# A change to a kernel

A Trainium2 kernel in Tile. Each change is traced through the code before it is run; then its result is given, and at the end why.

## The inputs

From the reference program:

~~~python
D_MODEL = 1024
BATCH = 1
SEQ = 256
DEPTH = 2
GRID_W = 64
CTX_LEN = 256
HEAD_DIM = 64
ROPE_BASE = 10000.0
RMS_EPS = 1e-6
GLA_HEADS = 4
GLA_DK = 32
GLA_DV = 64
GLA_LR = 16
GLA_NORMALIZER = 16.0
GLA_CHUNK = 64
DIFF_HEADS = 4
DIFF_HD = 64
DIFF_QB = 128
NA_HEADS = 4
NA_HD = 64
WIN_R = 8
WIN_C = 16
GLA_QK = GLA_HEADS * GLA_DK
GLA_V = GLA_HEADS * GLA_DV
DIFF_QK = DIFF_HEADS * 2 * DIFF_HD
DIFF_V = DIFF_HEADS * 2 * DIFF_HD
NA_W = NA_HEADS * NA_HD
MIX_WIDTH = GLA_V + DIFF_V + NA_W
IN_NAMES = ('gq', 'gk', 'gv', 'gg', 'gdf', 'gdb', 'dq', 'dk', 'dv', 'nq', 'nk', 'nv')
IN_SIZES = (GLA_QK, GLA_QK, GLA_V, GLA_V, GLA_LR, GLA_LR, DIFF_QK, DIFF_QK, DIFF_V, NA_W, NA_W, NA_W)
IN_COLS = sum(IN_SIZES)
FFN_DENSE = 2816
N_EXPERTS = 8
TOP_K = 2
FFN_EXPERT = 3584
N_DENSE = (DEPTH + 1) // 2
N_MOE = DEPTH // 2
kernel_name = 'hymba_gla_diff_natten_moe_prefix_dit'
_drawn_inputs = setup_inputs
def setup_inputs(seed: int = 0) -> dict:
    key = jax.random.key(seed)
    ks = jax.random.split(key, 24)
    f32 = jnp.float32
    nrm = lambda k, shape, s: jax.random.normal(k, shape, f32) * s
    D = D_MODEL
    return {
        'x': nrm(ks[0], (BATCH, SEQ, D), 1.0),
        'c': nrm(ks[1], (BATCH, D), 1.0),
        'ctx': nrm(ks[2], (BATCH, CTX_LEN, D), 1.0),
        'c_ctx': nrm(ks[3], (D,), 1.0),
        'w_mod': nrm(ks[4], (DEPTH, D, 6 * D), 0.5 * D ** -0.5),
        'b_mod': nrm(ks[5], (DEPTH, 6 * D), 0.01),
        'g_norm1': 1.0 + nrm(ks[6], (DEPTH, D), 0.1),
        'g_norm2': 1.0 + nrm(ks[7], (DEPTH, D), 0.1),
        'w_in': nrm(ks[8], (DEPTH, D, IN_COLS), D ** -0.5),
        'gla_w_dec_up': nrm(ks[9], (DEPTH, 2, GLA_LR, GLA_QK), GLA_LR ** -0.5),
        'gla_b_dec': nrm(ks[10], (DEPTH, 2, GLA_QK), 0.1),
        'gla_g_norm': 1.0 + nrm(ks[11], (DEPTH, GLA_DV), 0.1),
        'diff_lambda': nrm(ks[12], (DEPTH, 4, DIFF_HD), 0.1),
        'diff_g_norm': 1.0 + nrm(ks[13], (DEPTH, 2 * DIFF_HD), 0.1),
        'na_rpb': nrm(ks[14], (DEPTH, NA_HEADS, 2 * WIN_R - 1, 2 * WIN_C - 1), 0.1),
        'w_out': nrm(ks[15], (DEPTH, MIX_WIDTH, D), MIX_WIDTH ** -0.5),
        'w_ffn_gate': nrm(ks[16], (N_DENSE, D, FFN_DENSE), D ** -0.5),
        'w_ffn_up': nrm(ks[17], (N_DENSE, D, FFN_DENSE), D ** -0.5),
        'w_ffn_down': nrm(ks[18], (N_DENSE, FFN_DENSE, D), FFN_DENSE ** -0.5),
        'w_router': nrm(ks[19], (N_MOE, D, N_EXPERTS), D ** -0.5),
        'w_moe_gate': nrm(ks[20], (N_MOE, N_EXPERTS, D, FFN_EXPERT), D ** -0.5),
        'w_moe_up': nrm(ks[21], (N_MOE, N_EXPERTS, D, FFN_EXPERT), D ** -0.5),
        'w_moe_down': nrm(ks[22], (N_MOE, N_EXPERTS, FFN_EXPERT, D), FFN_EXPERT ** -0.5),
        'g_final': 1.0 + nrm(ks[23], (D,), 0.1),
    }
def setup_inputs(seed=0):
    import zlib
    import numpy as np
    out = dict(_drawn_inputs(seed))
    spreads = {}
    factors = {'b_mod': 3.014,
     'gla_b_dec': 6.884,
     'gla_g_norm': 3.104,
     'diff_lambda': 4.234,
     'na_rpb': 33.234}
    for name, (base, spread) in spreads.items():
        noise = np.random.default_rng([zlib.crc32(name.encode()), seed]).standard_normal(out[name].shape)
        drawn = base * np.exp(spread * noise) if base else spread * noise
        out[name] = __import__('jax').numpy.asarray(drawn.astype(out[name].dtype))
    for name, factor in factors.items():
        out[name] = (out[name] * factor).astype(out[name].dtype)
    return out
~~~

## The kernel

This version passes the check below. Parts that the changes do not touch are left out, as marked.

~~~python
import math
from contextlib import ExitStack
import numpy as np
import concourse.bass as bass
import concourse.tile as tile
from concourse import mybir
from concourse.bass import ds, ts
from concourse.masks import make_identity
from concourse._compat import with_exitstack
F32 = mybir.dt.float32
F32R = mybir.dt.float32r
U32 = mybir.dt.uint32
# ... lines 13 to 16 left out
PSUM = bass.MemoryType.PSUM
P = 128
D = 1024
KD = 8
NL = 256
NT = 512
FD = 2816
FE = 3584
NE = 8
# ... lines 26 to 29 left out
NBIG = 4
CAPS = [P] * NBIG + [P // 2] * (NE - NBIG)
LN_EXP = "natural_log_exp_and_others"
# ... lines 33 to 73 left out
    same = (p[:, None] // 64) == (p[None, :] // 64)
# ... lines 75 to 77 left out
def hybrid_backbone_kernel(
# ... lines 79 to 81 left out
    w_router, wm_g, wm_u, wm_d, g_final, k_tab, k_mask, out,
):
# ... lines 84 to 91 left out
    const = ctx.enter_context(tc.tile_pool(name="const", bufs=1))
# ... lines 93 to 98 left out
    res = ctx.enter_context(tc.tile_pool(name="res", bufs=1))
    xT = res.tile([P, KD, NT], F32, name="xT")
    vT = const.tile([P, 2, P], F32, name="vT")
    modT = [const.tile([P, 48, 2], F32, name=f"modT{l}") for l in range(2)]
    Sz = const.tile([P, KD, 32], F32, name="Sz")
    nc.gpsimd.memset(Sz, 0.0)
    big = ExitStack()
    wk = big.enter_context(tc.tile_pool(name="wk", bufs=2))
    hp = big.enter_context(tc.tile_pool(name="hp", bufs=1))
    wp = big.enter_context(tc.tile_pool(name="wp", bufs=2))
    pmm = big.enter_context(tc.tile_pool(name="pmm", bufs=2, space=PSUM))
    ptp = big.enter_context(tc.tile_pool(name="ptp", bufs=2, space=PSUM))
    psc = big.enter_context(tc.tile_pool(name="psc", bufs=4, space=PSUM))
    def tmp(name):
        return wk.tile([P, 512], F32, tag="t", name=name, bufs=8)
    def bank(pool, name):
        return pool.tile([P, 512], F32, tag="b", name=name)
    def load_w(dram, kk, n):
        w32 = wp.tile([P, 2048], F32, tag="w32", name="w32", bufs=3)
        wh = wp.tile([P, 2048], F32R, tag="wh", name="wh", bufs=2)
        wl = wp.tile([P, 2048], F32R, tag="wl", name="wl", bufs=2)
        m = kk * n
        with tc.high_priority(offset=PRI):
            nc.sync.dma_start(w32[:, :m].rearrange("p (k n) -> p k n", n=n), dram)
            act(wh[:, :m], w32[:, :m], AF.Copy)
            tt(wl[:, :m], w32[:, :m], f32(wh[:, :m]), ALU.subtract)
        return (wh[:, :m].rearrange("p (k n) -> p k n", n=n),
                wl[:, :m].rearrange("p (k n) -> p k n", n=n))
    def mm3(ps, stat, mov, first, last):
        (sh, sl), (mh, ml) = stat, mov
        mm(ps, lhsT=sh, rhs=mh, start=first, stop=False)
        mm(ps, lhsT=sh, rhs=ml, start=False, stop=False)
        mm(ps, lhsT=sl, rhs=mh, start=False, stop=last)
    nc.scalar.preload_act_table_set(LN_EXP)
# ... lines 133 to 147 left out
    sp = sps.enter_context(tc.tile_pool(name="sp", bufs=14))
    xld = []
    for t in range(4):
        xld.append(sp.tile([P, D], F32, tag="ld", name="xld"))
        nc.sync.dma_start(xld[t], (x if t < 2 else ctxt)[0, (t % 2) * P:(t % 2) * P + P, :])
    ssq0 = const.tile([P, 4], F32, name="ssq0")
    for t in range(4):
        jk = wp.tile([P, 1024], F32, tag="wmod", name="sqj", bufs=2)
# ... lines 156 to 161 left out
    act(ssq0, ssq0, AF.Ln, bias=eps_t, scale=1.0 / D)
# ... lines 163 to 172 left out
    gfT = vT[:, 0, 56:64]
# ... lines 174 to 180 left out
    def mod_finish(l, c0, ps, n):
        row = tmp("mrow")
        act(row[:, :n], ps[:, :n], AF.Copy)
        pt = bank(ptp, "ptmod")
# ... lines 185 to 187 left out
        mt = modT[l][:, c0 // P:c0 // P + nq, :]
        nc.vector.reduce_sum(mt, pt[:, :n].rearrange("p (q g s) -> p q s g", g=4, s=32)[:, :, 0:2, :], axis=AX.X)
        tt(mt, mt, bmT[l][:, c0 // P:c0 // P + nq].unsqueeze(2).to_broadcast([P, nq, 2]), ALU.add)
    def mod_cols(l, c0, n, pool=None):
        ps = bank(psc, "psmod")
        for k0 in (0, 4):
            if pool:
                w32 = pool.tile([P, D], F32, tag="ld", name="wmod0")
            else:
                w32 = wp.tile([P, 1024], F32, tag="wmod", name="wmod", bufs=2)
# ... lines 198 to 204 left out
    Amod = const.tile([P, 2, 2, KD, 2], F32, name="Amod")
    def make_A(l, n, ks=(0, 2, 4, 6)):
        g = (g1T if n == 0 else g2T)[l]
        o = 8 if n == 0 else 32
        for k in ks:
            a = Amod[:, l, n, k:k + 2]
            nc.vector.tensor_scalar_add(a, modT[l][:, o + k:o + k + 2, :], 1.0)
            tt(a, a, g[:, k:k + 2].unsqueeze(2).to_broadcast([P, 2, 2]), ALU.mult)
    def sumsq(acc, k, W):
# ... lines 214 to 216 left out
        if k == KD - 1:
# ... lines 218 to 220 left out
    def norm_rstd(acc, W):
        ps = bank(psc, "psn")
# ... lines 223 to 225 left out
        act(r[:, :W], ps[:, :W], AF.Ln, bias=eps_t, scale=1.0 / D)
        act(r[:, :W], r[:, :W], AF.Exp, scale=-0.5)
        return r
    def h_tiles():
        return (hp.tile([P, KD, NT], F32R, tag="hH", name="hH"),
                hp.tile([P, KD, NT], F32R, tag="hL", name="hL"))
    def norm_mod(l, n, r, W, h, ks=range(KD)):
        hH, hL = h
        o = 0 if n == 0 else 24
        for k in ks:
            t = tmp("nt")
            for s in range(W // NL):
                cs = slice(s * NL, s * NL + NL)
                sh = modT[l][:, o + k, s:s + 1]
# ... lines 240 to 256 left out
    class FirstProj:
        def __init__(self, l, W):
            self.l, self.W = l, W
        def load(self):
            g32 = tmp("g32")[:, :256]
            g = wk.tile([P, 512], F32R, tag="t", name="gdw", bufs=8)
# ... lines 263 to 266 left out
            self.ws = [(gv[:, 0], gv[:, 1]), load_w(win(self.l, C_GQ, 256), KD, 256)]
            self.ps = [bank(psc, "psp"), bank(pmm, "psp"), bank(pmm, "psp")]
        def load_v(self):
            self.wv = load_w(win(self.l, C_GV, 256), KD, 256)
        def run(self, h, ks):
            for k in ks:
                for i, (w, m0, mw, wc) in enumerate(((self.ws[0], 0, 32, NT), (self.ws[1], 0, P, self.W), (self.ws[1], P, P, NT))):
                    mm3(self.ps[i][:mw, :wc], (w[0][:, k, m0:m0 + mw], w[1][:, k, m0:m0 + mw]),
                        (h[0][:, k, :wc], h[1][:, k, :wc]), k == 0, k == KD - 1)
# ... lines 276 to 278 left out
    def proj_T(l, h, c0, ncols, W, dsts, rev=False, scale=None):
        hH, hL = h
        for b0 in range(0, ncols, 256):
            n = min(256, ncols - b0)
            w = load_w(win(l, c0 + b0, n), KD, n)
            for m0 in range(0, n, P):
# ... lines 285 to 287 left out
                for k in range(KD):
                    mm3(ps[:mw, :wcols], (w[0][:, k, m0:m0 + mw], w[1][:, k, m0:m0 + mw]),
                        (hH[:, k, :wcols], hL[:, k, :wcols]), k == 0, k == KD - 1)
# ... lines 291 to 297 left out
    def proj_tok(l, h, c0, ncols, tiles, dst, w0=None):
        hH, hL = h
        for b0 in range(0, ncols, 256):
            w = w0 or load_w(win(l, c0 + b0, 256), KD, 256)
            for t in tiles:
                ps = bank(pmm, "psq")
                for k in range(KD):
                    mm3(ps[:, :256], (hH[:, k, t * P:(t + 1) * P], hL[:, k, t * P:(t + 1) * P]),
                        (w[0][:, k, :], w[1][:, k, :]), k == 0, k == KD - 1)
                copy_bal(dst[:, t, b0:b0 + 256], ps[:, :256])
    def gla(l, h, fp, gqk, gv, gg, qdt, kit, stl, fill):
# ... lines 309 to 336 left out
        for d in range(2):
# ... lines 338 to 347 left out
            cum = tmp("gc")
# ... lines 349 to 377 left out
            S = None
            st = {}
            us = {}
            for tp in ((2, 0) if d == 0 else (2, 0)):
# ... lines 382 to 392 left out
                for n in order:
                    if n // 4 != tp // 2:
                        continue
                    st[n] = S
                    if n == order[-1]:
                        continue
                    pos = order.index(n)
                    Sn = stl[d][:, pos if full else (0, 1, 0, 2, 3, 4, 5)[pos], :]
                    if S is None:
                        nc.vector.tensor_copy(Sn, us[n])
                    else:
                        stt(Sn, S, dec[:, n:n + 1], us[n], op0=ALU.mult, op1=ALU.add)
                    S = Sn
# ... lines 406 to 409 left out
        for t in qt:
            parts = []
            for d in range(2):
# ... lines 413 to 417 left out
                am = (wk.tile([P, 512], F32, tag="att", name="gat", bufs=4) if d == 0 else tmp("gatb")).rearrange("p (h n) -> p h n", n=P)
# ... lines 419 to 425 left out
        for t in qt:
            po = bank(psc, "pso")
            first = [True, True]
            for d in range(2):
                for par in range(2):
                    n = 2 * t + par
                    if states[d][n] is None:
                        continue
                    mm(po[64 * par:64 * par + 64, :256], lhsT=qd[d][:, n * 64:n * 64 + 64], rhs=states[d][n],
                       start=first[par], stop=False, skip_group_check=True)
                    first[par] = False
# ... lines 437 to 460 left out
    def softmax_rows(ps, W, nsum, pe, col):
        mx = wk.tile([P, 1], F32, tag="mx", name="mx", bufs=6)
# ... lines 463 to 465 left out
        pt = bank(ptp, "ptp")
# ... lines 467 to 472 left out
        ps = [bank(psc, name) for _ in range(2)]
# ... lines 474 to 486 left out
    def diff(l, dq, dk, dv, heads, fill):
        for h in heads:
            for s in range(2 if l == 0 else 1):
# ... lines 490 to 492 left out
                aT = [wk.tile([P, 512], F32, tag="att", name="aT", bufs=4).rearrange("p (k n) -> p k n", n=NL)
                      for _ in range(nk // 2)]
                for qi in range(2):
                    pe = []
                    sm = wk.tile([P, 2], F32, tag="sm", name="sm", bufs=4)
# ... lines 498 to 540 left out
    def na(l, nq, nk_, nv, bias, fill):
        began = False
        for s in range(2 if l == 0 else 1):
# ... lines 544 to 546 left out
            for hp_ in range(2):
                aTs = [[wk.tile([P, 512], F32, tag="att", name="nT", bufs=4).rearrange("p (k n) -> p k n", n=NL)
                        for _ in range(nk // 2)] for _ in range(2)]
                for qi in range(2):
                    ps2 = scores("psn_", nq[:, hp_], nk_[:, hp_], W, s * NL + qi * P, k0)
                    for hh in range(2):
# ... lines 553 to 555 left out
                        sm = wk.tile([P, 2], F32, tag="sm", name="smn", bufs=4)
# ... lines 557 to 561 left out
                if not began:
                    began = True
                    yield
# ... lines 565 to 572 left out
    def residual(ps, l, g0, m, W):
        for s in range(W // NL):
            cs = slice(s * NL, s * NL + NL)
            stt(xT[:, m, cs], ps[:, cs], modT[l][:, g0 + m, s:s + 1], xT[:, m, cs], op0=ALU.mult, op1=ALU.add)
    def mixer(l, h, fp, fill):
# ... lines 578 to 581 left out
        zp = zs.enter_context(tc.tile_pool(name="zp", bufs=1, reuse_waits="tile"))
        zq = zr.enter_context(tc.tile_pool(name="zq", bufs=1, side="right", reuse_waits="tile"))
# ... lines 584 to 618 left out
        next(att)
        proj_tok(l, h, C_NV, 256, range(4), nv)
        fill()
        mH = hp.tile([P, KD, NT], F32R, tag="hH", name="mH")
        mL = hp.tile([P, KD, NT], F32R, tag="hL", name="mL")
# ... lines 624 to 636 left out
        for m2 in range(4):
            w = load_w(w_out[l, :, m2 * 256:m2 * 256 + 256].rearrange("(k p) n -> p k n", p=P), KD, 256)
            for mi in range(2):
                m = 2 * m2 + mi
                ps = bank(pmm, "psw")
                for k in range(KD):
                    mm3(ps[:, :W], (w[0][:, k, mi * P:(mi + 1) * P], w[1][:, k, mi * P:(mi + 1) * P]),
                        (mH[:, k, :W], mL[:, k, :W]), k == 0, k == KD - 1)
# ... lines 645 to 649 left out
    def ffn(h, fill):
        hH, hL = h
        fs = ExitStack()
        fp = fs.enter_context(tc.tile_pool(name="fp", bufs=12))
        acc = None
        for f0, f1 in ((0, 12), (12, 22)):
            gs = []
            for fb in range(f0, f1, 2):
                wg = load_w(wf_g[0, :, fb * P:(fb + 2) * P].rearrange("(k p) n -> p k n", p=P), KD, 256)
                wu = load_w(wf_u[0, :, fb * P:(fb + 2) * P].rearrange("(k p) n -> p k n", p=P), KD, 256)
                for fi in range(2):
                    pg, pu = bank(pmm, "psg"), bank(psc, "psu")
                    ms = slice(fi * P, fi * P + P)
                    for k in range(KD):
                        mm3(pg, (wg[0][:, k, ms], wg[1][:, k, ms]), (hH[:, k, :], hL[:, k, :]), k == 0, k == KD - 1)
                    for k in range(KD):
                        mm3(pu, (wu[0][:, k, ms], wu[1][:, k, ms]), (hH[:, k, :], hL[:, k, :]), k == 0, k == KD - 1)
                    g = tmp("fg")
                    act(g, pg, AF.Silu)
                    tt(g, g, pu, ALU.mult)
# ... lines 670 to 676 left out
            last = f1 == 22
            if last:
                acc = [tmp("nacc")]
            for m in range(KD):
                w = load_w(wf_d[0, f0 * P:f1 * P, m * P:(m + 1) * P].rearrange("(k p) n -> p k n", p=P), nf, P)
                ps = bank(pmm, "psd")
                for j in range(nf):
                    mm3(ps, (w[0][:, j, :], w[1][:, j, :]), gs[j], j == 0, j == nf - 1)
                residual(ps, 0, 40, m, NT)
                if last:
                    sumsq(acc, m, NT)
        fs.close()
        return acc
    def filler(todo, plan):
        plan = list(plan)
        def fill():
            for _ in range(int(plan.pop(0)) if plan else 0):
                if todo:
                    todo.pop(0)()
        return fill
    def pool(name, bufs=1, **kw):
        return ctx.enter_context(tc.tile_pool(name=name, bufs=bufs, reuse_waits="tile", **kw))
    mr32 = mpr = None
    ready = {}
    n_load = [0]
    def open_ring():
        nonlocal mr32
        mr32 = pool("mr32", 1, side="right")
    def ring_tile(nm):
        return mr32.tile([P, 2048], F32, tag=nm, name="e32")
    def convert(i, w32, dram, kk, n, pl):
        wh = pl.tile([P, 2048], F32R, tag="wh", name="eh")
        wl = pl.tile([P, 2048], F32R, tag="wl", name="el")
        w = w32 if len(w32.shape) == 3 else w32.rearrange("p (b n) -> p b n", n=256)
        if len(w32.shape) == 3:
            wv = w.rearrange("p (k h) n -> p k h n", k=kk)
            dv = dram.rearrange("p k (h n) -> p k h n", n=256)
            for hh in range(n // 256):
                nc.sync.dma_start(wv[:, :, hh], dv[:, :, hh])
        else:
            nc.sync.dma_start(w32.rearrange("p (k n) -> p k n", n=n), dram)
        st = 4 if i < 8 else (2 if i in (NE * 42 - 2, NE * 42 - 1) else 8)
        h3 = wh.rearrange("p (b n) -> p b n", n=256)
        l3 = wl.rearrange("p (b n) -> p b n", n=256)
        for a in range(0, 8, st):
            b = slice(a, a + st)
            act(h3[:, b], w[:, b], AF.Copy)
            tt(l3[:, b], w[:, b], f32(h3[:, b]), ALU.subtract)
        return wh, wl
    def prefetch(i):
        nonlocal mpr
        if i == 0:
            mpr = pool("mpr", 2, side="right")
        ready[i] = convert(i, ring_tile(f"r{i}"), wm_g[0, 0, i * 512:(i + 1) * 512, 0:512].rearrange("(k p) n -> p k n", p=P), 4, 512, mpr)
# ... lines 731 to 738 left out
    def start_mods(k0):
        mod_cols(0, P * k0, 256, sp)
        mod_cols(0, D + P * k0, 256, sp)
# ... lines 742 to 768 left out
    wr = const.tile([P, KD, 32], F32, name="wr")
# ... lines 770 to 788 left out
    tc.keep_in_program_order(nc.scalar.preload_act_table_set(LN_EXP))
# ... lines 790 to 797 left out
    fp.load()
    fp.load_v()
    fp.run(h, range(KD))
    acc = mixer(1, h, fp, filler(todo, FILLS[4]))
    fill = filler(todo, FILLS[5])
    make_A(1, 1)
    r = norm_rstd(acc, NL)
    fill()
    assert not todo
    for k in range(KD):
        t = tmp("nt2")[:, :NL]
        stt(t, xT[:, k, :NL], Amod[:, 1, 1, k, 0:1], r[:, :NL], op0=ALU.mult, op1=ALU.mult)
        act(xT[:, k, NL:NT], t, AF.Identity, bias=modT[1][:, 24 + k, 0:1])
    big.close()
    mp = pool("mp")
    mpc = pool("mpc")
# ... lines 814 to 820 stand in the diff
             "c": lambda: mpc.tile([P, 2048], F32, tag="w32", name="e32"),
             "xh": lambda: mp.tile([P, 2048], F32, tag="xeH0", name="e32"),
             "xl": lambda: mp.tile([P, 2048], F32, tag="xeL0", name="e32"),
             "xt": lambda: mp2.tile([P, 2048], F32, tag="xtk", name="e32"),
             "y": lambda: mp2.tile([P, 2048], F32, tag="y", name="e32"),
# ... lines 826 to 832 stand in the diff
    gates = mp.tile([P, 2, NE], F32, name="gates")
    posm = mp.tile([P, 2, NE], F32, name="posm")
    lg = mp.tile([P, 2, NE], F32, name="lg")
    sel = mp.tile([P, 2, NE], F32, name="sel")
    sc1 = mp.tile([P, 4], F32, name="sc1")
    cnt = mp.tile([P, NE], F32, name="cnt")
    posp = mp.tile([P, 2, NE], F32, name="posp")
    gatp = mp.tile([P, 2, NE], F32, name="gatp")
    perm = mp.tile([P, NE, NE], F32, name="perm")
    base = mp.tile([P, NE], F32, name="base")
    ordi = mp.tile([P, NE], I32, name="ordi")
    cnti = mp.tile([P, 1], I32, name="cnti")
    ssq = mp.tile([P, 2], F32, name="ssq")
    rank = mp2.tile([P, 2, NE, 2, NE], F32, name="rank")
    lgT = mp2.tile([P, NL], F32, name="lgT")
    plg = bank(pmt, "plg")
    for k in range(KD):
        g = 32 * (k % 4)
        mm(plg[g:g + 32, :NL], lhsT=wr[:, k, :], rhs=xT[:, k, NL:NT], start=k < 4, stop=k >= 4, skip_group_check=True)
    act(lgT, plg[:, :NL], AF.Copy)
    plt = bank(pmt, "plt")
    for t in range(2):
        nc.tensor.transpose(plt[:, t * P:(t + 1) * P], lgT[:, t * P:(t + 1) * P], ident)
# ... lines 856 to 862 stand in the diff
    nc.vector.reduce_sum(lg, plt[:, 0:2 * P].rearrange("p (t g s) -> p t s g", g=4, s=32)[:, :, 0:NE, :], axis=AX.X)
    a0 = lg.unsqueeze(2).to_broadcast([P, 2, NE, NE])
    a1 = lg.unsqueeze(3).to_broadcast([P, 2, NE, NE])
    tt(rank[:, :, :, 1], a0, a1, ALU.is_equal)
    tt(rank[:, :, :, 1], rank[:, :, :, 1],
       tb("eqlow", tab2, TAB_C).rearrange("p (o a b) -> p o a b", o=1, b=NE).to_broadcast([P, 2, NE, NE]), ALU.mult)
    tt(rank[:, :, :, 0], a0, a1, ALU.is_gt)
    nc.vector.reduce_sum(sel, rank, axis=AX.XY)
    ts_(sel, sel, 1.5, None, op0=ALU.is_lt)
    def split_h(i0, n):
        for t, cs, pt in hts[i0:i0 + n]:
            tc.keep_in_program_order(act(htH[:, t, cs], pt, AF.Copy))
            tc.keep_in_program_order(tt(htL[:, t, cs], pt, f32(htH[:, t, cs]), ALU.subtract))
    split_h(0, 1)
    ppos = bank(pmt, "ppos")
    mm(ppos[:, 0:16], lhsT=tb("triu", tab2, TAB_C), rhs=sel.rearrange("p t e -> p (t e)"), start=True, stop=False,
# ... lines 879 to 881 left out
    def onehots(e0, n, pos):
        return tt(S[:, :, e0:e0 + n, :], tb("iota", tab2, TAB_C).rearrange("p (a b n) -> p a b n", a=1, b=1).to_broadcast([P, 2, n, P]),
           pos[:, :, e0:e0 + n].unsqueeze(3).to_broadcast([P, 2, n, P]), ALU.is_equal)
    def onehots_twice():
        n = NE - NBIG
        it = tb("iota", tab2, TAB_C)[:, 0:P // 2].rearrange("p (a b n) -> p a b n", a=1, b=1).to_broadcast([P, n, 2, P // 2])
        for t in range(2):
            tt(S[:, t, NBIG:NE, :].rearrange("p e (d n) -> p e d n", d=2), it,
               posp[:, t, NBIG:NE].rearrange("p (e a b) -> p e a b", a=1, b=1).to_broadcast([P, n, 2, P // 2]), ALU.is_equal)
    tc.keep_in_program_order(onehots(0, 1, posm))
    split_h(1, 3)
    nc.vector.reduce_max(sc1[:, 0:2], lg, axis=AX.X)
    tt(gates, lg, sc1[:, 0:2].unsqueeze(2).to_broadcast([P, 2, NE]), ALU.subtract)
    act(gates, gates, AF.Exp)
    tt(gates, gates, sel, ALU.mult)
    nc.vector.reduce_sum(sc1[:, 2:4], gates, axis=AX.X)
    nc.vector.reciprocal(sc1[:, 2:4], sc1[:, 2:4])
    tt(gates, gates, sc1[:, 2:4].unsqueeze(2).to_broadcast([P, 2, NE]), ALU.mult)
    xtk = mp2.tile([P, 2, D], F32, tag="xtk", name="xtk")
    ga2b, y32, gfb, ga2s = xT[:, 0:4, NL:NT], xT[:, 4:8, NL:NT], xT[:, 0:4, 0:NL], xT[:, 6:8, 0:NL]
# ... lines 902 to 905 left out
    def order_experts():
# ... lines 907 to 910 left out
        key = mp.tile([P, NE], F32, name="key")
        nc.vector.tensor_copy(key, cnt)
        nc.vector.memset(key[:, 0:1], 2.0 * NL)
        rk = mp.tile([P, NE, 2, NE], F32, name="rk")
# ... lines 915 to 919 left out
        rank1 = mp.tile([P, NE], F32, name="rank1")
# ... lines 921 to 924 left out
        for src, dst in ((posm, posp), (gates, gatp)):
            w = mp.tile([P, 2, NE, NE], F32, tag="pw", name="pw")
# ... lines 927 to 929 left out
    def order_index():
        i8 = tb("iota", tab2, TAB_C)[:, 0:NE]
        capr = tb("cap", tab2, TAB_C)
        w = mp.tile([P, 2, NE, NE], F32, tag="pw", name="pw")
        o = mp.tile([P, NE], F32, name="o")
# ... lines 935 to 940 left out
        over = mp.tile([P, NE], F32, name="over")
        tt(over, cnt, base, ALU.subtract)
        ov = mp.tile([P, 1], F32, name="ov")
# ... lines 944 to 946 left out
    which = {}
    def load_order():
        for p in range(1, NE):
            which[p] = nc.values_load(ordi[0:1, p:p + 1], engines=(mybir.EngineType.SP,), min_val=0, max_val=NE - 1)
    def add_x():
# ... lines 952 to 958 left out
    def row_bc(dst, col):
        for q in range(2):
            pt = bank(pmt, "pbc")
            for k in range(4):
                mm(pt[:, k * P:(k + 1) * P], lhsT=col(4 * q + k).to_broadcast([P, P]), rhs=ident, start=True, stop=True)
            copy_bal(part(dst, q), half(pt))
    def slot32(i):
        if i < len(first):
            nm = first[i]
        else:
            nm = ring.pop(0)
            while i >= until.get(nm, i + 1):
                nm = ring.pop(0)
            ring.append(nm)
        return slots[nm]() if nm in slots else ring_tile(nm)
    def load_e(dram, kk, n):
        i = n_load[0]
        n_load[0] += 1
        wh, wl = ready[i] if i in ready else convert(i, slot32(i), dram, kk, n, (mpr, mpr, mpc)[i % 3])
        return wh.rearrange("p (k n) -> p k n", n=n), wl.rearrange("p (k n) -> p k n", n=n)
    def xe_tiles(g):
        return [mp.tile([P, KD, 256], F32R, tag=f"xe{c}{g}", name=f"xe{c}") for c in "HL"]
    def gather(sl, n, xe, o=0):
        for m in range(0, KD, 2):
            for part, (src, dst) in enumerate(((htH, xe[0]), (htL, xe[1]))):
                pt = bank(pmt, "pga")
                for mi in range(2):
                    for t in range(2):
                        mm(pt[:, mi * n:(mi + 1) * n], lhsT=src[:, t, (m + mi) * P:(m + mi + 1) * P], rhs=sl(t),
                           start=t == 0, stop=t == 1)
                pv = pt[:, :2 * n].rearrange("p (m n) -> p m n", n=n)
                if part == 0:
                    act(dst[:, m:m + 2, o:o + n], pv, AF.Copy)
                else:
                    nc.vector.tensor_copy(dst[:, m:m + 2, o:o + n], pv)
# ... lines 994 to 1000 stand in the diff
                for i, (src, t) in enumerate(((htH, 0), (htL, 0), (htH, 1), (htL, 1))):
                    mm(pt[:, mi * n:(mi + 1) * n], lhsT=src[:, t, (m + mi) * P:(m + mi + 1) * P],
                       rhs=S[:, t, NBIG:NE, 0:P // 2], start=i == 0, stop=i == 3)
            copy_bal(xs[:, m:m + 2, :], pt.rearrange("p (m n) -> p m n", n=n))
        return xs
    def gate_up(w_ap, xe, j, tag):
        ps = pgu.tile([P, 512], F32, tag=tag, name=tag)
        for half in range(2):
            w = load_e(w_ap[half * 512:(half + 1) * 512, j * 512:(j + 1) * 512].rearrange("(k p) n -> p k n", p=P), 4, 512)
            for k in range(4):
                mm3(ps, (xe[0][:, 4 * half + k, :], xe[1][:, 4 * half + k, :]), (w[0][:, k, :], w[1][:, k, :]),
# ... lines 1012 to 1018 stand in the diff
    def g_T(g):
        pt = bank(pmt, "pgt")
        for q in range(4):
            nc.tensor.transpose(pt[:, q * P:(q + 1) * P], g[:, q * P:(q + 1) * P], ident)
        gh = mp2.tile([P, 4, P], F32R, tag="gth", name="gth", bufs=2)
        gl = mp2.tile([P, 4, P], F32R, tag="gtl", name="gtl", bufs=2)
        pv = pt.rearrange("p (q n) -> p q n", n=P)
        act(gh, pv, AF.Copy)
        tt(gl, pv, f32(gh), ALU.subtract)
        return gh, gl
    NJ = FE // 512
    def down(w_ap, gt, j, pds):
        for half in range(2):
            w = load_e(w_ap[j * 512 + half * 256:j * 512 + (half + 1) * 256, :].rearrange("(k p) n -> p k n", p=P), 2, D)
            for k in range(2):
                q = 2 * half + k
                for (sh, mh, a, z) in ((0, 0, True, False), (0, 1, False, False), (1, 0, False, True)):
                    for o in range(2):
                        mm(pds[o], lhsT=gt[sh][:, q, :], rhs=w[mh][:, k, o * 512:(o + 1) * 512],
                           start=a and j == 0 and q == 0, stop=z and j == NJ - 1 and q == 3)
    def down_cols(w_ap, gt, pds, o):
        r0 = (NJ - 1) * 512
        w = load_e(w_ap[r0:r0 + 512, o * 512:(o + 1) * 512].rearrange("(k p) n -> p k n", p=P), 4, 512)
        for q in range(4):
            mm3(pds[o], (gt[0][:, q, :], gt[1][:, q, :]), (w[0][:, q, :], w[1][:, q, :]), False, q == 3)
    def scatter_pre(Sf, gate_col):
        pt = bank(pmt, "pst")
        for t in range(2):
            nc.tensor.transpose(pt[:, t * P:(t + 1) * P], f32(Sf(t)), ident)
        for t in range(2):
            mm(pt[:, 256:257], lhsT=f32(Sf(t)), rhs=gate_col(t), start=t == 0, stop=t == 1)
        ST = mp2.tile([P, 256], F32R, tag="ST", name="ST", bufs=2)
        nc.vector.tensor_copy(ST, pt[:, 0:256])
        gs = mp.tile([P, 1], F32, tag="gs", name="gs", bufs=2)
        nc.vector.tensor_copy(gs, pt[:, 256:257])
        return ST, gs, mp2.tile([P, 2, D], F32R, tag="y", name="yHL")
    def scatter_half(sc, pds, o, first=False):
        ST, gs, yHL = sc
        yo = part(y32, o)
        cs = slice(o * 512, (o + 1) * 512)
        yH, yL = yHL[:, 0, cs], yHL[:, 1, cs]
        stt(yo, half(pds[o]), gs, part(ga2b, o), op0=ALU.mult, op1=ALU.mult)
        act(half(yH), yo, AF.Copy)
        tt(half(yL), yo, half(f32(yH)), ALU.subtract)
        for t in range(2):
            py = bank(pmt, "py")
            mm(py, lhsT=ST[:, t * P:(t + 1) * P], rhs=yH, start=True, stop=False)
            mm(py, lhsT=ST[:, t * P:(t + 1) * P], rhs=yL, start=False, stop=True)
            if first:
# ... lines 1068 to 1074 stand in the diff
            pg = gate_up(wg, xe, j, "pg")
            if prev is not None:
                gt = g_T(prev)
            elif tail:
                tail[0]()
            pu = gate_up(wu, xe, j, "pu")
            g = act_mul(pg, pu)
            if prev is not None:
                if pds is None:
                    pds = [pdn.tile([P, 512], F32, tag=f"pd{o}", name="pd") for o in range(2)]
                down(wd, gt, j - 1, pds)
# ... lines 1086 to 1111 stand in the diff
        w32 = slot32(i)
# ... lines 1113 to 1119 stand in the diff
        def g_Ts(g):
# ... lines 1121 to 1132 stand in the diff
                    q = 2 * hf + k
                    for o in range(2):
                        mm(pd[0][H * o:H * o + H, :], lhsT=gt[:, q, :], rhs=w[:, k, o * 512:(o + 1) * 512],
# ... lines 1136 to 1142 stand in the diff
                for k in range(4):
                    kk = 4 * hf + k
                    for o in range(2):
                        mm(ps[H * o:H * o + H, :], lhsT=xv[:, kk, :], rhs=ws[o][:, k, :], start=kk == 0, stop=kk == KD - 1,
                           skip_group_check=True)
                if hf == 0:
                    if prev is not None:
# ... lines 1150 to 1156 stand in the diff
                down_s(gt, j - 1)
# ... lines 1158 to 1165 stand in the diff
        def t1():
            if end:
                tc.keep_in_program_order(nc.scalar.preload_act_table_set(LN_EXP))
                new_xg()
            down_s(last[0], NJ - 1)
            pt = bank(pmt, "pst")
            for t in range(2):
                nc.tensor.transpose(pt[:, t * P:(t + 1) * P], f32(S[:, t, e, :]), ident)
            for t in range(2):
                mm(pt[:, 256:257], lhsT=f32(S[:, t, e, :]), rhs=gatp[:, t, e:e + 1], start=t == 0, stop=t == 1)
            ST = mp2.tile([P, 256], F32, tag="ST", name="STs", bufs=2)
            nc.vector.tensor_copy(ST, pt[:, 0:256])
            gs = mp.tile([P, 1], F32, tag="gs", name="gs", bufs=2)
            nc.vector.tensor_copy(gs, pt[:, 256:257])
            yo = part(y32, e % 2)
            stt(yo, half(pd[0]), gs, ga2s, op0=ALU.mult, op1=ALU.mult)
            for t in range(2):
                pys = []
                for o in range(2):
                    py = bank(pmt, "py")
                    mm(py, lhsT=ST[H * o:H * o + H, t * P:(t + 1) * P], rhs=yo[H * o:H * o + H], start=True, stop=True)
                    pys.append(py)
                for o in range(2):
                    cs = slice(o * 512, (o + 1) * 512)
                    tt(xtk[:, t, cs], xtk[:, t, cs], pys[o], ALU.add)
            if end:
                for o in range(2):
                    end(o)
        return t0, t1
# ... lines 1195 to 1201 stand in the diff
        for t in range(2):
            xo = half(xtk[:, t, o * 512:(o + 1) * 512])
            act(junk, xo, AF.Square, accum_out=ssq4[:, t, o:o + 1])
            tt(half(xg[:, t, o * 512:(o + 1) * 512]), xo, part(gfb, o), ALU.mult)
    def finish():
        tt(ssq, ssq4[:, :, 0], ssq4[:, :, 1], ALU.add)
        act(ssq, ssq, AF.Ln, bias=eps_t, scale=1.0 / D)
        act(ssq, ssq, AF.Exp, scale=-0.5)
        for t in range(2):
            for o in range(2):
                cs = slice(o * 512, (o + 1) * 512)
                xo = xg[:, t, cs]
                if o == 0:
                    act(xo, xo, AF.Copy, scale=ssq[:, t:t + 1])
                else:
                    nc.vector.tensor_scalar_mul(xo, xo, ssq[:, t:t + 1])
                (nc.scalar if o == 0 else nc.sync).dma_start(out[0, t * P:(t + 1) * P, cs], xo)
    def gather_at(e, n, xe, o=0):
        return gather(lambda t: S[:, t, e:e + n, :].rearrange("p e n -> p (e n)"), n * P, xe, o)
# ... lines 1221 to 1256 stand in the diff
        pc = mp3.tile([P, 2], F32, name="pc")
        gc = mp3.tile([P, 2], F32, name="gc")
        bc = mp3.tile([P, 1], F32, name="bc")
        S2 = mp3.tile([P, 2, P], F32R, name="S2")
        xe2 = xe_tiles(1)
        for blk in range(2):
            with tc.For_i(0, NE, 1) as ei:
                nc.vector.tensor_copy(pc, posm[:, :, ds(ei, 1)].rearrange("p t o -> p (t o)"))
                nc.vector.tensor_copy(gc, gates[:, :, ds(ei, 1)].rearrange("p t o -> p (t o)"))
                nc.vector.tensor_copy(bc, base[:, ds(ei, 1)])
                ts_(pc, pc, bc, float(P * blk), op0=ALU.subtract, op1=ALU.subtract)
                for t in range(2):
                    ts_(S2[:, t, :], tb("iota", tab2, TAB_C), pc[:, t:t + 1], None, op0=ALU.is_equal)
# ... lines 1270 to 1276 stand in the diff
            square(o)
        finish()
_INS = ['x', 'c', 'ctx', 'c_ctx', 'w_mod', 'b_mod', 'g_norm1', 'g_norm2', 'w_in', 'gla_w_dec_up', 'gla_b_dec',
        'gla_g_norm', 'diff_lambda', 'diff_g_norm', 'na_rpb', 'w_out', 'w_ffn_gate', 'w_ffn_up', 'w_ffn_down',
        'w_router', 'w_moe_gate', 'w_moe_up', 'w_moe_down', 'g_final']
_OUTS = [((1, 256, 1024), 'float32')]
def kernel(**inputs):
    import numpy as _np
    import concourse.bacc as _bacc
    import concourse.tile as _tile
    from concourse import mybir as _mybir
    from concourse.bass_utils import run_bass_kernel_spmd as _run
    nc = _bacc.Bacc("TRN2", target_bir_lowering=False, num_devices=1)
    arrays, args = {}, []
    vals = {name: inputs[name] for name in _INS}
    vals['k_tab'], vals['k_mask'] = host_consts()
    for name, v in vals.items():
        a = _np.ascontiguousarray(v)
        arrays[f"in_{name}_dram"] = a
        args.append(nc.dram_tensor(f"in_{name}_dram", a.shape, _mybir.dt.from_np(a.dtype), kind="ExternalInput").ap())
    for i, (shape, dtype) in enumerate(_OUTS):
        dt = _mybir.dt.from_np(_np.dtype(dtype))
        args.append(nc.dram_tensor(f"out_{i}_dram", shape, dt, kind="ExternalOutput").ap())
    with _tile.TileContext(nc) as tc:
        hybrid_backbone_kernel(tc, *args)
# ... lines 1302 to 1304 left out
~~~

## The check

Each version is built for the chip and then run in the instruction-level simulator with its race detector on. The run must end, and the outputs must be finite and agree with the reference within bounds. A version can fail by a data race, a semaphore race, a deadlock, NaN or inf, wrong values, a read of memory that it has not written, or a refusal by the build. The simulator fills memory that was never written with NaN and refuses most reads of bytes that still belong to an earlier tile. Tile gives a tile its slot at its first write; tiles of one tag take their slots in the order in which the code first writes them, while other ready work may be reordered; a deadlock over slots is found when the kernel is built.

## Change 1, to the kernel above

~~~diff
--- before.py
+++ after.py
@@ -814,7 +814,7 @@
     mp2 = pool("mp2")
     mpw = pool("mpw")
     mp3 = pool("mp3")
-    pgu = pool("pgu", 2, space=PSUM)
+    pgu = pool("pgu", 1, space=PSUM)
     pdn = pool("pdn", 1, space=PSUM)
     pmt = pool("pmt", 2, space=PSUM)
     slots = {"w": lambda: mpw.tile([P, 2048], F32, tag="w32", name="e32"),
@@ -826,7 +826,7 @@
              "xc": lambda: xT[:, :, NL:NT]}
     first = ["r0", "r1", "r2", "w", "c", "r0", "r1", "xh", "xl", "xt", "y", "r2", "xc"]
     ring = ["w", "c", "r0", "r1", "xh", "xl", "xt", "y", "r2", "xc"]
-    until = {"xc": 36, "xt": 42, "y": 42, "xh": 62, "xl": 62}
+    until = {"xc": 36, "xt": 42, "y": 42, "xh": 48}
     htH = mp.tile([P, 2, D], F32R, name="htH")
     htL = mp.tile([P, 2, D], F32R, name="htL")
     S = mp.tile([P, 2, NE, P], F32R, name="S")
@@ -856,7 +856,7 @@
     hts = []
     for q in range(2):
         for t in range(2):
-            pt = pgu.tile([P, 512], F32, tag="pg" if t == 0 else "pu", name="pht")
+            pt = (pgu if q == 0 else pdn).tile([P, 512], F32, tag=(("pg", "pu"), ("pd0", "pd1"))[q][t], name="pht")
             for k in range(4):
                 nc.tensor.transpose(pt[:, k * P:(k + 1) * P], xT[:, 4 * q + k, NL + t * P:NL + (t + 1) * P], ident)
             hts.append((t, slice(q * 512, (q + 1) * 512), pt))
@@ -994,7 +994,7 @@
         return xe
     def gather_small():
         n = (NE - NBIG) * (P // 2)
-        xs = mp.tile([P, KD, n], F32, tag="xeH1", name="xs")
+        xs = mp.tile([P, KD, n], F32, tag="xeH0", name="xs")
         for m in range(0, KD, 2):
             pt = bank(pmt, "pga")
             for mi in range(2):
@@ -1012,7 +1012,7 @@
                     half == 0 and k == 0, half == 1 and k == 3)
         return ps
     def act_mul(pg, pu):
-        g = mp2.tile([P, 512], F32, tag="eg", name="eg", bufs=2)
+        g = mp2.tile([P, 512], F32, tag="eg", name="eg")
         act(g, pg, AF.Silu)
         tt(g, g, pu, ALU.mult)
         return g
@@ -1068,7 +1068,7 @@
                 copy_bal(xtk[:, t, cs], py)
             else:
                 tt(xtk[:, t, cs], xtk[:, t, cs], py, ALU.add)
-    def expert(xe, wg, wu, wd, Sf, gate_col, tail, hooks=None, first=False, end=None):
+    def expert(xe, wg, wu, wd, Sf, gate_col, tail, first=False):
         pds = None
         prev = None
         for j in range(NJ):
@@ -1086,26 +1086,23 @@
             elif tail:
                 tail[1]()
             prev = g
-            for f in (hooks or {}).get(j, ()):
-                f()
+            yield
         last = []
         def t0():
             last.append(g_T(prev))
         def t1():
-            if end:
-                tc.keep_in_program_order(nc.scalar.preload_act_table_set(LN_EXP))
-                sc = scatter_pre(Sf, gate_col)
-                new_xg()
-                for o in range(2):
-                    down_cols(wd, last[0], pds, o)
-                    scatter_half(sc, pds, o)
-                    end(o)
-                return
             down(wd, last[0], NJ - 1, pds)
             sc = scatter_pre(Sf, gate_col)
             for o in range(2):
                 scatter_half(sc, pds, o, first)
         return t0, t1
+    def run_expert(*args):
+        g = expert(*args)
+        while True:
+            try:
+                next(g)
+            except StopIteration as stop:
+                return stop.value
     def load_raw(dram, kk, n):
         i = n_load[0]
         n_load[0] += 1
@@ -1113,7 +1110,7 @@
         wv = w32.rearrange("p (k n) -> p k n", n=n)
         nc.sync.dma_start(wv, dram)
         return wv
-    def expert_small(xs, wg, wu, wd, e, tail, hooks, end=None):
+    def expert_small(xs, wg, wu, wd, e, tail, end=None):
         H = P // 2
         xv = xs[:, :, (e - NBIG) * H:(e - NBIG + 1) * H]
         pd = [None]
@@ -1121,12 +1118,12 @@
             pt = bank(pmt, "pgt")
             for q in range(4):
                 nc.tensor.transpose(pt[:, q * H:(q + 1) * H], g[0:H, q * P:(q + 1) * P], ident[0:H, 0:H])
-            gt = mp2.tile([P, 4, H], F32, tag="gth", name="gts", bufs=2)
+            gt = mp2.tile([P, 4, H], F32, tag="gts", name="gts")
             copy_bal(gt, pt[:, 0:4 * H].rearrange("p (q n) -> p q n", n=H))
             return gt
         def down_s(gt, j):
             if pd[0] is None:
-                pd[0] = pdn.tile([P, 512], F32, tag=f"pd{e % 2}", name="pds")
+                pd[0] = pdn.tile([P, 512], F32, tag="pds", name="pds")
             for hf in range(2):
                 w = load_raw(wd[j * 512 + hf * 256:j * 512 + (hf + 1) * 256, :].rearrange("(k p) n -> p k n", p=P), 2, D)
                 for k in range(2):
@@ -1136,7 +1133,7 @@
                            start=j == 0 and q == 0, stop=j == NJ - 1 and q == 3, skip_group_check=True)
         prev = None
         for j in range(NJ):
-            ps = pgu.tile([P, 512], F32, tag=("pg", "pu")[j % 2], name="pgs")
+            ps = pgu.tile([P, 512], F32, tag="ps", name="pgs")
             for hf in range(2):
                 ws = [load_raw(w_ap[hf * 512:(hf + 1) * 512, j * 512:(j + 1) * 512].rearrange("(k p) n -> p k n", p=P), 4, 512)
                       for w_ap in (wg, wu)]
@@ -1150,7 +1147,7 @@
                         gt = g_Ts(prev)
                     elif tail:
                         tail[0]()
-            g = mp2.tile([P, 512], F32, tag="eg", name="eg", bufs=2)
+            g = mp2.tile([P, 512], F32, tag="es", name="es")
             act(g[0:H], ps[0:H], AF.Silu)
             tt(g[0:H], g[0:H], ps[H:P], ALU.mult)
             if prev is not None:
@@ -1158,8 +1155,7 @@
             elif tail:
                 tail[1]()
             prev = g
-            for f in (hooks or {}).get(j, ()):
-                f()
+            yield
         last = []
         def t0():
             last.append(g_Ts(prev))
@@ -1195,7 +1191,7 @@
     xg = None
     def new_xg():
         nonlocal xg
-        xg = mp.tile([P, 2, D], F32, tag="xeH0", name="xg")
+        xg = mp.tile([P, 2, D], F32, tag="xeH1", name="xg")
     ssq4 = mp.tile([P, 2, 2], F32, name="ssq4")
     junk = xT[:, 4:6, 0:NL]
     def square(o):
@@ -1221,36 +1217,45 @@
     xes = {}
     x01 = xe_tiles(1)
     gather_at(0, 1, x01)
-    def gather_pair():
-        xes[2] = gather_at(2, 2, xe_tiles(0))
     def gather_rest():
         xes[NBIG] = gather_small()
     def stack_ga2():
         for o in range(2):
             hs = slice(64 * o, 64 * o + 64)
             nc.vector.tensor_copy(ga2s[hs], part(ga2b, o)[hs])
-    plan = {(0, 1): [order_experts], (0, 2): [order_index, lambda: onehots(1, 1, posp)], (0, 4): [lambda: gather_at(1, 1, x01, P), load_order],
-            (0, 6): [lambda: row_bc(ga2b, lambda k: modT[1][:, 40 + k, 0:1])],
-            (1, 1): [lambda: onehots(2, 2, posp)], (1, 4): [gather_pair],
-            (2, 3): [add_x], (2, 5): [stack_ga2],
-            (3, 1): [onehots_twice], (3, 4): [gather_rest],
-            (4, 3): [lambda: row_bc(gfb, lambda k: gfT[:, k:k + 1])]}
-    tail = None
-    for e in range(NE):
+    LAG = 4
+    def weights(e):
         if e == 0:
-            ws = [w[0, 0] for w in (wm_g, wm_u, wm_d)]
-        else:
-            ws = [w[0, ds(which[e], 1)].rearrange("o a b -> (o a) b") for w in (wm_g, wm_u, wm_d)]
-        hooks = {j: f for (ee, j), f in plan.items() if ee == e}
-        if e >= NBIG:
-            tail = expert_small(xes[NBIG], *ws, e, tail, hooks, square if e == NE - 1 else None)
-            continue
-        xe, h = (x01, e * P) if e < 2 else (xes[2], (e - 2) * P)
-        xv = (xe[0][:, :, h:h + P], xe[1][:, :, h:h + P])
-        gt_ = gates if e == 0 else gatp
-        tail = expert(xv, *ws, lambda t, e=e: S[:, t, e, :], lambda t, e=e, g=gt_: g[:, t, e:e + 1], tail, hooks, e == 0)
-    tail[0]()
-    tail[1]()
+            return [w[0, 0] for w in (wm_g, wm_u, wm_d)]
+        return [w[0, ds(which[e], 1)].rearrange("o a b -> (o a) b") for w in (wm_g, wm_u, wm_d)]
+    def full_ones():
+        tail = None
+        for e in range(NBIG):
+            h = e % 2 * P
+            xv = (x01[0][:, :, h:h + P], x01[1][:, :, h:h + P])
+            gt_ = gates if e == 0 else gatp
+            tail = yield from expert(xv, *weights(e), lambda t, e=e: S[:, t, e, :], lambda t, e=e, g=gt_: g[:, t, e:e + 1], tail, e == 0)
+        tail[0]()
+        tail[1]()
+    def small_ones():
+        tail = None
+        for e in range(NBIG, NE):
+            tail = yield from expert_small(xes[NBIG], *weights(e), e, tail, square if e == NE - 1 else None)
+        tail[0]()
+        tail[1]()
+    after = {0: [order_experts], 1: [order_index], 2: [onehots_twice], 3: [gather_rest, load_order],
+             4: [lambda: row_bc(ga2b, lambda k: modT[1][:, 40 + k, 0:1]), lambda: onehots(1, 3, posp)],
+             5: [lambda: gather_at(1, 1, x01, P)],
+             8: [add_x], 9: [stack_ga2], 10: [lambda: gather_at(2, 1, x01, 0)], 17: [lambda: gather_at(3, 1, x01, P)],
+             16: [lambda: row_bc(gfb, lambda k: gfT[:, k:k + 1])]}
+    bigs, smalls = full_ones(), small_ones()
+    for i in range(NBIG * NJ + LAG):
+        next(bigs, None)
+        if i >= LAG:
+            next(smalls, None)
+        for f in after.get(i, ()):
+            f()
+    next(smalls, None)
     finish()
     cv = nc.values_load(cnti[0:1, 0:1], min_val=0, max_val=NL)
     with tc.If(cv > 0):
@@ -1270,7 +1275,7 @@
                 gather(lambda t: S2[:, t, :], P, xe2)
                 xv = (xe2[0][:, :, 0:P], xe2[1][:, :, 0:P])
                 sq_ = lambda w: w[0, ds(ei, 1)].rearrange("o a b -> (o a) b")
-                for f in expert(xv, sq_(wm_g), sq_(wm_u), sq_(wm_d), lambda t: S2[:, t, :], lambda t: gc[:, t:t + 1], None):
+                for f in run_expert(xv, sq_(wm_g), sq_(wm_u), sq_(wm_d), lambda t: S2[:, t, :], lambda t: gc[:, t:t + 1], None):
                     f()
         new_xg()
         for o in range(2):
~~~

### Trace

1. The hunks in diff order:
 - `pgu` goes from `bufs` 2 to 1.
 - `until` becomes `xc` 36, `xt` 42, `y` 42, `xh` 48, with `xl` unlimited.
 - The four `pht` tiles go to tags `pg`, `pu`, `pd0`, `pd1`.
 - `xs` moves from tag `xeH1` to `xeH0`.
 - `eg` goes to one slot.
 - `expert` and `expert_small` become generators, and `run_expert` drains one.
 - `gth` becomes `gts` in the small path, `pd{e%2}` becomes `pds`, `pg`/`pu` become `ps`, and `eg` becomes `es`.
 - `xg` moves to `xeH1`.
 - `plan` is replaced by `after`. The big and small experts are interleaved with `LAG = 4`, and `gather_pair` disappears.

2. PSUM space. `pgu` has tags `pg`, `pu`, `ps` at one bank each (3). `pdn` has `pd0`, `pd1`, `pds` (3). `pmt` has tag `b` with two slots (2). The sum is 8 banks of 2 KiB, exactly what the Trainium skill's PSUM page gives per partition. It fits, and the interleaved groups of big and small experts lie in separate banks, so neither group's start clears the other's bits.

3. Does one `eg` slot block? In a trip the order is `pg = gate_up`, `gt = g_T(prev)`, `pu = gate_up`, `g = act_mul`. The transposes of `prev` precede the new write. At j=0 of the next expert, `tail[0]()` makes the same read before `act_mul`. `es` follows the same order through `g_Ts(prev)`, and `gts` is read by `down_s` before the next `g_Ts`. `pds` is read by `t1` at j=0 of the following small expert and rewritten only at j=1. These close.

4. Are the producers in time? `load_order` runs after i=3 and `weights(4)` is evaluated at i=4. `gather_rest` also runs after i=3, after `onehots_twice` at 2. `onehots(1, 3, posp)` runs after 4 and `gather_at(1, ...)` after 5, while expert 1 begins at i=7. Half 0 of `x01` is refilled after 10 (expert 0 ended its gate/up at 6, expert 2 starts at 14). Half P is refilled after 17 (expert 1 ended at 13, expert 3 starts at 21). `xtk` is first written by expert 0's tail at i=7, then comes `add_x` after 8, then the first small tail at i=11. `stack_ga2` at 9 precedes that tail. This order holds.

5. Load numbers under the new order. `gate_up` makes two loads and `down` two.
 - i=0: loads 0–3.
 - i=1: 4–9.
 - i=2: 10–15.
 - i=3: 16–21.
 - i=4: big 22–27, then small j=0 with 28–31 (two `hf` times `wg`, `wu`).
 - i=5: big 32–37, small 38–43.
 - i=6: 44–55.
 - i=7: big 56–61.

6. Names from `slot32`. `first` covers 0–12, with `xh` at 7 and `xc` at 12. The ring then gives 13 `w`, 14 `c`, 15 `r0`, 16 `r1`, 17 `xh`, 18 `xl`, 19 `xt`, 20 `y`, 21 `r2`, 22 `xc`, 23 `w`, 24 `c`, 25 `r0`, 26 `r1`, 27 `xh`, 28 `xl`, 29 `xt`, 30 `y`, 31 `r2`, 32 `xc`, 33 `w`, 34 `c`, 35 `r0`, 36 `r1`, 37 `xh`, and so on. Load 42 finds `xc` expired and takes `w`. The last `y` and `xt` loads are 40 and 39, ahead of the tail at i=7 that writes `yHL` and `xtk`, so those two tags close.

7. Does tag `xeH0` survive the move of `xs`? `"xh": lambda: mp.tile([P, 2048], F32, tag="xeH0", ...)` and `xs = mp.tile([P, KD, n], F32, tag="xeH0", name="xs")` share one slot, because `mp = pool("mp")` has `bufs=1`. The order of first writes on this tag is load 7, load 17, `xs` (after i=3, when load 21 is past), load 27, load 37, load 47. `until["xh"] = 48` lets loads 27, 37 and 47 through.

8. When can `xs` be released? `xv = xs[:, :, ...]` is read by every small expert, from i=4 to i=31 (four experts of seven trips starting at 4). Load 27 is the second `down` load of expert 0 at i=4, and it needs the slot freed by the last small read at i=31.

9. Could the small experts run ahead, so that load 27 merely comes late? Small j=0 needs loads 28–31 (`xl`, `xt`, `y`, `r2`), which may be free. Small j=1 needs 38–43, and load 42 takes tag `w`, whose previous holder is load 33, a big load. Load 33 frees `w` only through its `convert`, which writes a `wh` tile from `(mpr, mpr, mpc)[33 % 3]` = `mpr`. Load 27 also uses `mpr` (27 % 3 = 0), and its `wh` tile is first written before those of 28 and later, since tiles of one tag are written in code order. The `wh` of load 33 therefore waits behind the `wh` of load 27, which has no `w32` to convert. Small loads 42 and 43 never get their slots, the small experts never finish reading `xs`, and load 27 never gets `xeH0`. Also, load 37 wants the same tag before 47. The cycle is closed on every schedule: load 27 waits for `xs`, `xs` waits for small j=1 and later, and those wait for load 27.

10. Correction to the wording of step 9: loads 28–31 are raw and take no `wh` tile. The next `mpr` `wh` tiles after 27 are those of 33 and 34 (32 % 3 = 2 goes to `mpc`). The conclusion stands.

11. `xc` against `ga2b`. `row_bc(ga2b, ...)` runs after i=4, when 32 loads are issued. `ga2b` is `xT[:, 0:4, NL:NT]`. Load 32 takes `xc`, that is `xT[:, :, NL:NT]`, and `convert` fills all eight blocks of 256. It therefore overwrites `ga2b` with weights, and `scatter_half` at i=7 would multiply by them. This would give wrong values, if the kernel got so far.

12. `xg` on `xeH1`: `x01[0]` holds it until expert 3's last gate/up at i=27. `new_xg()` in the last small tail comes after, and the overflow branch writes `xe_tiles(1)` later still. This closes.

13. Weighing. The step 11 fault gives wrong numbers only when the program executes. The step 9 cycle is over slots, is certain on any order the scheduler may choose, and is found when the kernel is built, so it comes first. The forecast is a deadlock on tag `xeH0` between `xs` and load 27.

Verdict before the run: it deadlocks (chance of passing: 3 in 100).

### Result

The version deadlocked.

~~~text
DeadlockException: Deadlock detected!
Tile e32_8667 (needed by I-8670, InstDMACopy from kernel.py::717) is waiting for a slot of tag 'xeH0' of pool 'mp' (bufs=1); all of that tag's slots are held by xs_8452.
Tile e32_8963 (needed by I-8966, InstDMACopy from kernel.py::717) is waiting for a slot of tag 'r1' of pool 'mr32' (bufs=1); all of that tag's slots are held by e32_8812.
Tile e32_8884 (needed by I-8885, InstDMACopy from kernel.py::1111) is waiting for a slot of tag 'w32' of pool 'mpw' (bufs=1); all of that tag's slots are held by e32_8745.
Tile eh_8946 (needed by I-8949, InstActivation from kernel.py::723) is waiting for a slot of tag 'wh' of pool 'mpc' (bufs=1); all of that tag's slots are held by eh_8792.
If the tiles on a line above must be live at the same time, raise bufs= for their tag or give some of them another tag.
  line 1305, in kernel: with _tile.TileContext(nc) as tc:
~~~

## Trying a fix

Steps 8 and 9 found this: `e32_8667` is load 27 under name `xh`, waiting for `xeH0`, held by `xs_8452`. Name `xh` must end before `xs`. Step 11's clobber of `ga2b` is mended too: `xc` must end after load 22.

~~~diff
--- before.py
+++ after.py
@@ -827,5 +827,5 @@
     first = ["r0", "r1", "r2", "w", "c", "r0", "r1", "xh", "xl", "xt", "y", "r2", "xc"]
     ring = ["w", "c", "r0", "r1", "xh", "xl", "xt", "y", "r2", "xc"]
-    until = {"xc": 36, "xt": 42, "y": 42, "xh": 48}
+    until = {"xc": 28, "xt": 42, "y": 42, "xh": 22}
     htH = mp.tile([P, 2, D], F32R, name="htH")
     htL = mp.tile([P, 2, D], F32R, name="htL")
~~~

Loads 7 and 17 keep `xh`; load 27 takes `xl`, so `xs` stays alone on `xeH0`. The shifted ring would offer `xc` to raw load 31, whose two-dimensional rearrange cannot take it, but limit 28 passes it over for `w`. Loads 44 and later skip `xt` and `y`, before trip 7. Every remaining slot closes in program order. No space is added by the patch. The left-out lines carry the remaining risk. Chance of passing: 86 in 100.

The patched version passed the check.

The pass confirms that the two limits suffice together; neither was run alone, and the patched version was not run on a chip. The patch cures the slot fault for the check. It gives up `xh` from load 27 on and `xc` from load 31 on. "`xc` must end after load 22" is too strict: ending it earlier avoids the overwrite too. A separate tag for `xs` is another place to mend the slot wait, given space.

## Why change 1 failed

The rule that decides the case is given with the check: a tile gets its slot at its first write, and tiles of one tag are first written in code order. Before the change `xs` stood on `xeH1`, away from the load name `xh`, and small experts ran after the big ones. The second fault was an overwrite: no load may draw a region while lasting data in it is still to be read.

On a chip. The build stops while the instructions are being ordered, so no program exists and nothing reaches a chip.

The trace in hindsight. The forecast of the trace was right. Steps 8 and 9 decided it, with load 27 behind `xs` and the way back through loads 42 and 33.

Step 7 is false in "load 37, load 47" and "lets loads 27, 37 and 47 through". `xc` is dropped at load 42, which takes `w`, so the third is load 46 (42 `w`, 43 `c`, 44 `r0`, 45 `r1`, 46 `xh`). Step 9 repeats it in "before 47".

The message settles the slot wait. The link from 33 back to 27 is not named in it and rests on the order rule. Step 11's overwrite of `ga2b` by load 32 was never run, since the failing version did not build. The patched version lacks it: without `xh` the ring would next offer `xc` at load 31, and the limit of 28 drops it there.

To carry over. When a long-lived tile moves onto a one-slot tag that a rotating list of load buffers also uses, count the loads in the new order, dropped entries included, and check that no load that draws that tag after the tile's first write is one that the tile's remaining reads wait for. Ending the list's use of the tag before the tile's first write is one way to make sure of it. Dropping one entry shifts all later ones, so recount which load draws each remaining name.
